# A change to a kernel

A Trainium2 kernel in raw Bass. Each change is traced through the code before it is run; then its result is given, and at the end why.

## The inputs

From the reference program:

~~~python
D_MODEL = 1024
BATCH = 1
SEQ = 512
DEPTH = 1
D_CONV = D_MODEL
CONV_WIDTH = 3
N_HEADS = 16
HEAD_DIM = 64
D_ATTN = N_HEADS * HEAD_DIM
ATTN_PATTERNS = ((128, 1), (512, 4), (2048, 16))
QB = 128
IN_COLS = 4 * D_CONV + 4 * D_ATTN + 2 * D_MODEL
EPS = 1e-6
NEG_INF = -1e30
FORCE_SCORE = 1e9
ROPE_THETA = 500000.0
Q_BLOCK = 128
A_HEADS = 8
A_KV_HEADS = 2
A_HEAD_DIM = 64
A_ROPE_DIM = A_HEAD_DIM // 4
CMP_LEN = 32
CMP_STRIDE = 16
CMP_HIDDEN = 256
SLC_LEN = 64
SLC_TOPK = 16
WINDOW = 512
A_WIDTH = A_HEADS * A_HEAD_DIM
A_KV_WIDTH = A_KV_HEADS * A_HEAD_DIM
B_HEADS = 8
Q_LORA = 256
KV_LORA = 128
B_NOPE = 64
B_ROPE = 32
B_V = 64
B_QK = B_NOPE + B_ROPE
B_WIDTH = B_HEADS * B_V
MIX_WIDTH = A_WIDTH + B_WIDTH
IN_SIZES = (A_WIDTH, A_KV_WIDTH, A_KV_WIDTH, A_KV_WIDTH, A_KV_WIDTH, A_KV_WIDTH, A_KV_WIDTH,
            3 * A_HEADS, Q_LORA, KV_LORA, B_ROPE)
IN_WIDTH = sum(IN_SIZES)
P_HEADS = 8
N_KEYS = 128
N_EXPERTS = N_KEYS * N_KEYS
P_KEY_DIM = 256
P_TOPK = 16
def setup_inputs(seed=0):
    out = dict(first_inputs(seed))
    for name, value in second_inputs(seed + 1).items():
        if name != "x":
            out[name + "_2"] = value
    return out
def setup_inputs(seed=0):
    import zlib
    import numpy as np
    out = dict(_drawn_inputs(seed))
    spreads = {}
    factors = {'norm_g': 3.433,
     'b_merge': 8.0,
     'norm1_gain_2': 3.031,
     'nsa_q_gain_2': 8.0,
     'nsa_kc_gain_2': 8.0,
     'nsa_ks_gain_2': 8.0,
     'nsa_kw_gain_2': 8.0,
     'mla_q_lora_gain_2': 5.789,
     'mla_kv_lora_gain_2': 5.125,
     'mla_q_gain_2': 6.065,
     'mla_k_gain_2': 5.643,
     'out_gain_a_2': 5.417,
     'out_gain_b_2': 5.332,
     'norm2_gain_2': 8.0,
     'peer_w_q_2': 5.375,
     'peer_sub_keys_2': 5.353,
     'peer_u_2': 5.925,
     'peer_v_2': 5.339}
    for name, (base, spread) in spreads.items():
        noise = np.random.default_rng([zlib.crc32(name.encode()), seed]).standard_normal(out[name].shape)
        drawn = base * np.exp(spread * noise) if base else spread * noise
        out[name] = __import__('jax').numpy.asarray(drawn.astype(out[name].dtype))
    for name, factor in factors.items():
        out[name] = (out[name] * factor).astype(out[name].dtype)
    return out
~~~

## The kernel

This version passes the check below. Parts that the changes do not touch are left out, as marked.

~~~python
from contextlib import ExitStack
import concourse.bass as bass
import numpy as np
from concourse import mybir
F32 = mybir.dt.float32
F32R = mybir.dt.float32r
I32 = mybir.dt.int32
U32 = mybir.dt.uint32
ALU = mybir.AluOpType
ACT = mybir.ActivationFunctionType
AX = mybir.AxisListType.X
P = 128
T = 512
TT = T // P
D = 1024
KC = D // P
EPS = 1e-6
NEG = -1e30
LOWEST = -3e38
J_A = 0
J_B = J_A + 64
J_C = J_B + 32
J_D = J_C + 8
J_E = J_D + 14
J_F = J_E + 8
# ... lines 26 to 34 left out
RING = 4
AHEAD = 2
N_CMP = 31
# ... lines 38 to 42 left out
QBANK = [(0, 0), (0, 128), (1, 0), (2, 0)]
# ... lines 44 to 46 left out
def _consts():
    parts, at = [], 0
    def put(name, a):
        nonlocal at
        a = np.asarray(a, np.float32)
        full = np.zeros((P, a.shape[1]), np.float32)
        full[: a.shape[0]] = a
        CONST[name] = (at, at + a.shape[1])
        at += a.shape[1]
        parts.append(full)
# ... lines 57 to 80 left out
    f_b[80:96] = inv_b
# ... lines 82 to 87 stand in the diff
    t = p[:, None, None] + P * np.arange(TT)[None, :, None]
    put("cmp_mask", np.where(end[None, None, :] <= t, 0.0, NEG).reshape(P, -1))
# ... lines 90 to 101 left out
N_GAIN = 121
class Job:
    def __init__(self, m, i=0, per=RING):
        assert per % RING == 0
        self.n = i * per + m
        self.turn = i * (per // RING) + m // RING
        self.slot = m % RING
        self.parts = (m, i, per)
    def ahead(self, by=AHEAD):
        m, i, per = self.parts
        return Job(m + by, i, per)
def two_layer_kernel(nc, tiles, x_t, consts, gains, alibi, positions, cmp_w1, cmp_w2, w_uq, w_ukv,
                     sub_keys, gates_dram, acts_dram, out):
    ctx = ExitStack()
    with ctx:
        def sem(name):
            return ctx.enter_context(nc.semaphore(name))
        KB = 1024
        base = nc.sbuf_base if isinstance(nc.sbuf_base, int) else 0
        base = (base + 63) // 64 * 64
        def at(name, place, shape, dt=F32):
            return nc.alloc_sbuf_tensor_at(name, shape, dt, offset=base + int(place))
# ... lines 124 to 127 left out
        res = at("res", 48 * KB, [P, KC, T])
        act_hi = at("act_hi", 64 * KB, [P, KC, T], F32R)
        act_lo = at("act_lo", 80 * KB, [P, KC, T], F32R)
# ... lines 131 to 142 left out
        neg_half = cols("neg_half", 64)
        ms = cols("ms", 64)
        rstd = cols("rstd", 64)
# ... lines 146 to 163 left out
        R = (place + 31) // 32 * 32
# ... lines 165 to 175 left out
        bias = at("bias", A0 + 26 * KB, [P, 2, T])
# ... lines 177 to 179 left out
        mg_hi = at("mg_hi", A0, [P, KC, T], F32R)
        mg_lo = at("mg_lo", A0 + 16 * KB, [P, KC, T], F32R)
        tg = at("tg", A0 + 32 * KB, [P, 2, T])
# ... lines 183 to 189 stand in the diff
        krg = at("krg", R + 38 * KB, [P, T])
# ... lines 191 to 214 left out
        probT2 = at("probT2", R + 60 * KB, [P, 2, TT, T])
# ... lines 216 to 222 stand in the diff
        ssb = at("ssb", R, [P, 16, P])
# ... lines 224 to 244 left out
        bank = [ctx.enter_context(nc.psum_tensor(f"bank{i}", [P, T], F32)) for i in range(8)]
        def k(name, rows=slice(0, P), cols=None):
            a, b = CONST[name]
            return con[rows, a:b] if cols is None else con[rows, a + cols.start:a + cols.stop]
        def g(name, j=0, rows=slice(0, P)):
# ... lines 250 to 256 stand in the diff
        job_done = sem("job_done")
# ... lines 258 to 263 stand in the diff
        scores_made, scores_masked, negmax_made = sem("scores_made"), sem("scores_masked"), sem("negmax_made")
        probs_exp, inv_made, probs_scaled = sem("probs_exp"), sem("inv_made"), sem("probs_scaled")
        probs_turned, turned_copied, heads_mixed = sem("probs_turned"), sem("turned_copied"), sem("heads_mixed")
        conv_step, zc_tanh, za_tanh = sem("conv_step"), sem("zc_tanh"), sem("za_tanh")
        yc_made, ya_made, ychi_made, yahi_made, y_split = (sem(s) for s in ("yc_made", "ya_made", "ychi_made", "yahi_made", "y_split"))
        merged, mghi_made, mg_split = sem("merged"), sem("mghi_made"), sem("mg_split")
# ... lines 270 to 273 left out
        def S(name):
            if name not in NS:
                NS[name] = sem(name)
            return NS[name]
# ... lines 278 to 285 left out
        def multiply(pe, j, hi, lo, before=None):
            pe.wait_ge(lo_made, j.n + 1 + RING)
            pe.wait_ge(taken[j.slot], j.turn + 1)
            for kc in range(KC):
                w = slice(kc * P, (kc + 1) * P)
                wh, wl = whi[:, j.slot, w], wlo[:, j.slot, w]
                if before:
                    before(kc)
                pe.matmul(bank[j.slot][:, :], wh, hi[:, kc, :], start=(kc == 0), stop=False)
                pe.matmul(bank[j.slot][:, :], wh, lo[:, kc, :], start=False, stop=False)
                last = pe.matmul(bank[j.slot][:, :], wl, hi[:, kc, :], start=False, stop=(kc == KC - 1))
            last.then_inc(job_done, 1)
        def result_of(eng, j):
            eng.wait_ge(job_done, j.n + 1 + RING)
        def was_taken(eng, j):
            eng.wait_ge(taken[j.slot], j.turn + 2)
        PASSES = []
        for c in range(4):
            for grp in range(2):
                rows = slice(64 * grp, 64 * grp + 64)
                for b in range(2):
                    PASSES.append(dict(
                        q=qh[rows, c, :], k=ksw[rows, b, :], v=[vtb[:, b, kb, rows] for kb in range(TT)],
                        rows=rows, rq=(rq_a, 2 * c + grp), gate=(c + 4 * grp, 1 + b), first=(b == 0), last=False,
                        head=2 * c + grp if b else None, chunk=c, group=grp, opens=(b == 0 and grp == 0),
                        closes=(b == 1 and grp == 1)))
        for h in range(8):
            rows = slice(64 * (h % 2), 64 * (h % 2) + 64)
            PASSES.append(dict(
# ... lines 315 to 321 stand in the diff
        def pass_scores(pe, p):
            x = PASSES[p]
            if p:
                pe.wait_ge(S("p_masked"), 4 * p)
# ... lines 326 to 357 left out
        def pass_mix(pe, p):
            x = PASSES[p]
            rows = x["rows"]
            pe.wait_ge(S("p_copied"), 4 * p + 4)
            if x["opens"] and x["chunk"]:
                pe.wait_ge(S("o_taken"), x["chunk"])
            for kb in range(TT):
                last = pe.matmul(bank[6][rows, kb * P:T], x["v"][kb], probT2[:, p % 2, kb, kb * P:T],
                                 start=(x["first"] and kb == 0), stop=(x["last"] and kb == TT - 1))
            if x["head"] is not None:
                pe.wait_ge(S("c_copied"), x["head"] + 1)
                grp = x["group"]
                last = pe.matmul(bank[6][rows, :], vcs[0:N_CMP, 64 * grp:64 * grp + 64], cprobT[0:N_CMP, :],
                                 start=False, stop=True)
            last.then_inc(S("p_mixed"), 1)
# ... lines 373 to 401 left out
        def _(pool):
            pool.dma_start(con[:, :], consts).then_inc(const_landed, 16)
            pool.dma_start(gain[:, :], gains).then_inc(const_landed, 16)
# ... lines 405 to 440 stand in the diff
                    .then_inc(S(f"wg_landed{slot}"), 16)
# ... lines 442 to 456 left out
            with pool.Fori(0, GROUPS // 2 - 1) as g2:
                for slot in range(2):
                    pool.wait_ge(S("gated"), g2 * 16 + 8 * (slot + 1))
                    load_gates(g2 * 2 + (2 + slot), slot)
                    result_of(pool, Job(J_V + GJ * slot + GJ - 1, g2, 2 * GJ))
# ... lines 462 to 484 stand in the diff
                for qt in range(TT):
                    b, col = QBANK[qt]
                    pe.matmul(bank[4 + b][:, col:col + QW[qt]], qT[rows, qt * P:(qt + 1) * P],
                              kT[rows, 0:QW[qt]], start=True, stop=True).then_inc(scores_made, 1)
# ... lines 489 to 534 left out
            with pe.Fori(0, 4) as i:
                for m in range(8):
# ... lines 537 to 554 stand in the diff
                    last = pe.transpose(bank[4 + b][:, tt * P:(tt + 1) * P], vsw[:, b, tt * P:(tt + 1) * P], ident)
# ... lines 556 to 578 left out
            for kv in range(2):
                rows = slice(64 * kv, 64 * kv + 64)
                for half in range(2):
                    for l in range(CMP_LEN):
                        last = pe.matmul(bank[kv][:, 62 * half:62 * half + 62], w1s[rows, l, half * P:(half + 1) * P],
# ... lines 584 to 590 stand in the diff
                                     diag[:, 4 * (u % 2) + tt, :], start=True, stop=True)
                last.then_inc(row_made, 1)
            def rotate(r_, rows, w, x):
                if r_ >= 2:
                    pe.wait_ge(S("rot_used"), r_ - 1)
                pe.matmul(bank[4 + r_ % 2][rows, :], w, x, start=True, stop=True).then_inc(S("rot_made"), 1)
# ... lines 597 to 616 left out
            for grp in range(2):
                for half in range(2):
                    last = pe.matmul(bank[3][0:N_CMP, 64 + 64 * grp:128 + 64 * grp],
                                     hid[:, 2 + half, grp * N_CMP:(grp + 1) * N_CMP], w2s[:, 1, half, :],
                                     start=(half == 0), stop=(half == 1))
            last.then_inc(S("kc_made"), 1)
            pe.wait_ge(S("kc_copied"), 3)
            pe.matmul(bank[7][0:N_CMP, 96:98], kc_sq[:, :], halves, start=True, stop=True).then_inc(ssq_made, 1)
# ... lines 625 to 631 stand in the diff
            last.then_inc(row_made, 1)
            pe.wait_ge(S("kc_normed"), 1)
            pe.matmul(bank[3][:, 320:320 + N_CMP], k("rot64"), kcr[:, :], start=True, stop=True).then_inc(S("kc_rot"), 1)
# ... lines 635 to 651 left out
            def product_sums(p):
                pe.wait_ge(S("prod_taken"), p + 1)
# ... lines 654 to 660 stand in the diff
                    product_sums(p - 1)
# ... lines 662 to 676 left out
            for p in range(len(PASSES)):
                if p + 2 < len(PASSES):
                    pass_scores(pe, p + 2)
# ... lines 680 to 713 stand in the diff
                for hc in range(16):
                    last = pe.matmul(bank[4 + hc // 4][:, (hc % 4) * P:(hc % 4 + 1) * P],
# ... lines 716 to 722 stand in the diff
# ... lines 723 to 751 left out
            with pe.Fori(0, GROUPS // 2) as g2:
                for slot in range(2):
                    for dc in range(KC):
                        def part_split(kc):
                            if dc == 0:
                                pe.wait_ge(S("h_split"), g2 * 16 + (8 * slot + kc + 1))
                        multiply(pe, Job(J_V + GJ * slot + dc, g2, 2 * GJ), h_hi[:, slot, :, :],
# ... lines 759 to 773 stand in the diff
# ... lines 774 to 823 left out
            with act.Fori(0, 4) as i:
                def J(m):
                    return Job(J_B + m, i, 8)
                for h in range(2):
# ... lines 828 to 838 left out
                    act.activation(mg_hi[:, bass.ds(i * 2 + h, 1), :], m1[:, :], ACT.Copy,
                                   scale=0.5).then_inc(mghi_made, 1)
            for m in range(8):
                make_hi(act, Job(J_C + m).ahead())
                was_taken(act, Job(J_C + m))
# ... lines 844 to 852 stand in the diff
                act.activation(dst, src, ACT.Square).then_inc(sm, 1)
            make_hi(act, Job(J_D).ahead())
            for j in range(2):
# ... lines 856 to 859 left out
                act.activation(rope[:, 2 * j, :], angle_abs[:, j, :], ACT.Sin, scale=-1.0,
                               bias=k("half_pi")).then_inc(S("rope_made"), 1)
            act.wait_ge(S("rope_made"), 6)
            for m in range(14):
                j = Job(J_D + m)
# ... lines 865 to 870 stand in the diff
                    copy(cqr[:, m, :], b[:, :], part)
                    square(sqc[:, m, :], b[:, :], tk)
# ... lines 873 to 897 left out
            square(kc_sq[:, :], bank[3][:, 0:N_CMP], S("kc_copied"))
            copy(vcs[0:N_CMP, :], bank[3][0:N_CMP, 64:192], S("kc_copied"))
            for p in range(20):
# ... lines 901 to 907 stand in the diff
# ... lines 908 to 932 left out
            def pass_copy(p):
# ... lines 934 to 941 left out
                if x["head"] is not None:
# ... lines 943 to 945 left out
                    copy(cprobT[0:N_CMP, :], bank[7][0:N_CMP, :], S("c_copied"))
            def pass_out(p):
                x = PASSES[p]
# ... lines 949 to 954 stand in the diff
                if p + 1 < len(PASSES):
                    pass_exp(p + 1)
# ... lines 957 to 966 stand in the diff
            for m in range(8):
# ... lines 968 to 973 stand in the diff
            for m in range(16):
                j = Job(J_F + m)
# ... lines 976 to 988 left out
            def scale_routes(tt):
# ... lines 990 to 992 left out
                for h in range(8):
                    act.activation(ssb[:, 2 * h:2 * h + 2, :],
                                   bank[4 + h // 2][:, (h % 2) * 256:(h % 2) * 256 + 256].rearrange("p (a n) -> p a n", a=2),
                                   ACT.Copy, scale=rstd[:, tt * 8 + h:tt * 8 + h + 1]).then_inc(S("routes_scaled"), 1)
            def copy_selection(tt):
                act.wait_ge(S("sel_turned"), tt + 1)
                copy(selT[:, :, tt * P:(tt + 1) * P], bank[4][:, 0:3 * P].rearrange("p (n t) -> p n t", n=3),
# ... lines 1000 to 1009 stand in the diff
# ... lines 1010 to 1069 left out
        def _(dve):
# ... lines 1071 to 1073 left out
            dve.sem_inc(mg_split, 1)
# ... lines 1075 to 1101 stand in the diff
                dve.memset(waited[:, e:e + 1], 0.0)
                for qt in range(TT):
                    b, col = QBANK[qt]
# ... lines 1105 to 1170 left out
            with dve.Fori(0, 4) as i:
                def J(m):
                    return Job(J_B + m, i, 8)
                for h in range(2):
# ... lines 1175 to 1191 left out
                    dve.scalar_tensor_tensor(out=mg_lo[:, chunk, :], in0=m1[:, :], scalar=0.5,
                                             in1=mg_hi[:, chunk, :].bitcast(F32), op0=ALU.mult,
                                             op1=ALU.subtract).then_inc(mg_split, 1)
            for m in range(8):
                make_lo(dve, Job(J_C + m).ahead())
                j = Job(J_C + m)
                result_of(dve, j)
# ... lines 1199 to 1229 stand in the diff
            def angles():
# ... lines 1231 to 1253 left out
            for m in range(14):
                make_lo(dve, Job(J_D + m).ahead())
                if m == 7:
                    for grp in range(2):
                        was_taken(dve, Job(J_D + 4 + grp))
                        src = kvc[:, grp, :]
                        src = bass.AP(tensor=src.tensor, offset=src.offset,
                                      ap=[list(src.ap[0]), [1, CMP_LEN], [CMP_STRIDE, N_CMP]])
                        pos = gain[:, GAIN["pos"]:GAIN["pos"] + CMP_LEN].unsqueeze(2).broadcast_to((P, CMP_LEN, N_CMP))
                        dve.tensor_tensor(kp[:, :, grp * N_CMP:(grp + 1) * N_CMP], src, pos, ALU.add)\
# ... lines 1264 to 1293 stand in the diff
            def apply_rope(r_, x, rows=slice(0, P), table=0):
# ... lines 1295 to 1300 left out
                dve.tensor_tensor(x, x, rope[rows, 2 * table, :], ALU.mult).then_inc(S("rope_half"), 1)
                dve.wait_ge(S("rope_half"), r_ + 1)
                dve.tensor_tensor(x, x, tmp, ALU.add).then_inc(S("roped"), 1)
            for c in range(4):
# ... lines 1305 to 1324 stand in the diff
            apply_rope(5, ksw[:, 1, :])
# ... lines 1326 to 1330 left out
            dve.tensor_tensor(kc_tmp[:, :], bank[3][:, 320:320 + N_CMP], at_ends(1), ALU.mult).then_inc(S("kc_step"), 1)
            dve.tensor_tensor(kcr[:, :], kcr[:, :], at_ends(0), ALU.mult).then_inc(S("kc_step"), 1)
            dve.wait_ge(S("kc_step"), 2)
            dve.tensor_tensor(kcr[:, :], kcr[:, :], kc_tmp[:, :], ALU.add).then_inc(S("kc_roped"), 1)
            r96 = slice(64, 96)
            dve.wait_ge(S("kr_squared"), 2)
# ... lines 1337 to 1347 stand in the diff
            for h in range(9):
# ... lines 1349 to 1355 stand in the diff
            causal, cmask = k("causal"), k("cmp_mask")
            def pass_mask(p):
                x, s3 = PASSES[p], 4 * (p % 3)
                for qt in range(TT):
                    b, col = QBANK[qt]
# ... lines 1361 to 1420 left out
            for p in range(len(PASSES)):
# ... lines 1422 to 1464 stand in the diff
            def then(ins):
                q[0] += 1
                ins.then_inc(step, 1)
                dve.wait_ge(step, q[0])
# ... lines 1469 to 1613 left out
    q, kc, vc, ks, vs, kw, vw, gt, cq, ckv, kr = (w2[:, cut[j]:cut[j + 1]] for j in range(11))
# ... lines 1615 to 1628 left out
    gains = np.zeros((P, N_GAIN), np.float32)
    def put(name, v):
        gains[:v.shape[0], GAIN[name]:GAIN[name] + v.shape[1]] = v
# ... lines 1632 to 1673 left out
~~~

## The check

Each version is built for the chip and then run in the instruction-level simulator with its race detector on. The run must end, and the outputs must be finite and agree with the reference within bounds. A version can fail by a data race, a semaphore race, a deadlock, NaN or inf, wrong values, a read of memory that it has not written, or a refusal by the build. The simulator fills memory that was never written with NaN and refuses most reads of bytes that still belong to an earlier tile.

## Change 1, to the kernel above

~~~diff
--- before.py
+++ after.py
@@ -82,6 +82,7 @@
     put("freq", np.stack([f_a, f_b], 1))
     put("valid", (p[:, None] >= CMP_LEN - 1))
     put("half_pi", np.full((P, 1), np.pi / 2))
+    put("eps", np.full((P, 1), EPS))
     delta = p[:, None] + (T - P) - np.arange(T)[None, :]
     put("causal", np.where(delta >= 0, 0.0, NEG))
     end = np.arange(N_CMP) * CMP_STRIDE + CMP_LEN - 1
@@ -183,7 +184,9 @@
         sq = at("sq", R, [P, KC, T])
         sq2 = at("sq2", R + 16 * KB, [P, KC, T])
         hg = at("hg", R + 32 * KB, [P, KC, T])
+        xn = at("xn", R, [P, KC, T])
         diag = at("diag", R + 86 * KB, [P, 8, P])
+        rrow = at("rrow", R + 86 * KB, [P, 2, T])
         w1s = at("w1s", R, [P, CMP_LEN, 256])
         cqr = at("cqr", R + 32 * KB, [P, 2, T])
         ckvr = at("ckvr", R + 36 * KB, [P, T])
@@ -216,7 +219,7 @@
         cprobT = at("cprobT", R + 76 * KB, [P, T])
         o_a = at("o_a", R + 33 * KB, [P, 4, T])
         o_b = at("o_b", R + 90 * KB, [P, 4, T])
-        sqo = at("sqo", R + 60 * KB, [P, 8, T])
+        sqo = at("sqo", R + 78 * KB, [P, 4, T])
         pq = at("pq", R + 32 * KB, [P, 16, T])
         sqf = at("sqf", R + 64 * KB, [P, 16, T])
         subk = at("subk", R + 16 * KB, [P, 16, P])
@@ -250,7 +253,7 @@
             a = GAIN[name] + j
             return gain[rows, a:a + 1]
         ident, ones = k("ident"), k("ones")
-        const_landed, x_landed = sem("const_landed"), sem("x_landed")
+        const_landed, x_landed = sem("const_landed"), [sem(f"x_landed{i}") for i in range(4)]
         raw_landed = [sem(f"raw_landed{i}") for i in range(RING)]
         hi_made = sem("hi_made")
         lo_made = sem("lo_made")
@@ -258,6 +261,7 @@
         taken = [sem(f"taken{i}") for i in range(RING)]
         setup_done, halfb_made = sem("setup_done"), sem("halfb_made")
         sq_made, ssq_made, ms_made, rstd_made = (sem(s) for s in ("sq_made", "ssq_made", "ms_made", "rstd_made"))
+        sums_made, roots_made, rrow_made = (sem(s) for s in ("sums_made", "roots_made", "rrow_made"))
         diag_made, row_made, normed, hi_act, lo_act = (sem(s) for s in ("diag_made", "row_made", "normed", "hi_act", "lo_act"))
         v_turned, vtok_copied = sem("v_turned"), sem("vtok_copied")
         bias_landed = [sem("bias_landed0"), sem("bias_landed1")]
@@ -315,7 +319,6 @@
                 q=mq[0:96, h, :], k=mk[0:96, h, :], v=[mv[:, kb, 64 * h:64 * h + 64] for kb in range(TT)],
                 rows=rows, rq=(rq_b, h), gate=None, first=True, last=True, head=None, chunk=4 + h // 2,
                 opens=(h % 2 == 0), closes=(h % 2 == 1)))
-        DIAG_O = 12 + 24 + 2 + 32
         def rq_col(x, tt):
             t, h = x["rq"]
             return t[:, tt * 8 + h:tt * 8 + h + 1]
@@ -405,36 +408,28 @@
             pool.memset(neg_half[:, :], -0.5).then_inc(setup_done, 1)
             pool.memset(prod[:, 0:2], 0.0).then_inc(setup_done, 1)
             pool.wait_ge(setup_done, 2)
-            pool.wait_ge(ms_made, 1)
-            pool.tensor_tensor(rstd[:, 0:4], ms[:, 0:4], neg_half[:, 0:4], ALU.pow).then_inc(rstd_made, 1)
             with pool.Fori(0, KC) as c:
                 for e in range(2):
                     pool.wait_ge(scores_masked, c * 8 + 1)
                     pool.dma_start(bias[:, e, :], alibi[bass.ds(c * 2 + e, 1), :, :]).then_inc(bias_landed[e], 16)
-            pool.wait_ge(ms_made, 2)
-            pool.tensor_tensor(rstd[:, 0:4], ms[:, 0:4], neg_half[:, 0:4], ALU.pow).then_inc(rstd_made, 1)
-            pool.wait_ge(ms_made, 3)
-            pool.tensor_tensor(rstd[:, 4:8], ms[:, 4:8], neg_half[:, 0:4], ALU.pow).then_inc(rstd_made, 1)
             def power(n_ms, n, rows=P, view=None):
                 pool.wait_ge(ms_made, n_ms)
                 view = view or (lambda t: t[0:rows, 0:n])
                 pool.tensor_tensor(view(rstd), view(ms), view(neg_half), ALU.pow).then_inc(rstd_made, 1)
-            pool.wait_ge(job_done, J_C + RING)
+            pool.wait_ge(job_done, J_C + 1 + RING)
             pool.dma_start(pos_i[:, :], positions.broadcast_to((P, T))).then_inc(S("pos_landed"), 16)
             pool.dma_start(w2s[:, :, :, :], cmp_w2).then_inc(S("w2_landed"), 16)
             pool.wait_ge(job_done, J_D + 1 + RING)
             pool.dma_start(w1s[:, :, :], cmp_w1).then_inc(S("w1_landed"), 16)
-            power(6, 14, view=lambda t: t[:, 0:64].rearrange("p (t n) -> p t n", t=TT)[:, :, 0:14])
-            power(7, 2, rows=N_CMP)
+            power(3, 14, view=lambda t: t[:, 0:64].rearrange("p (t n) -> p t n", t=TT)[:, :, 0:14])
+            power(4, 2, rows=N_CMP)
             pool.wait_ge(S("hidden_made"), 2)
             pool.dma_start(wuq[:, :, :], w_uq).then_inc(S("wuq_landed"), 16)
             pool.dma_start(wukv[:, :, :, :], w_ukv).then_inc(S("wukv_landed"), 16)
-            power(8, 64)
-            power(9, 8)
-            power(10, 4)
+            power(5, 64)
             pool.wait_ge(job_done, J_F + 1 + RING)
             pool.dma_start(subk[:, :, :], sub_keys).then_inc(S("subk_landed"), 16)
-            power(11, 32)
+            power(6, 32)
             def load_gates(grp, slot):
                 pool.dma_start(wg[:, slot, :, :, :].rearrange("p b j t -> p b (j t)"),
                                gates_dram[:, :, bass.ds(grp * GJ, GJ), :].rearrange("b p j t -> p b (j t)"))\
@@ -462,23 +457,16 @@
                     load_acts(g2 * 2 + (2 + slot), slot)
         @block.tensor
         def _(pe):
-            def sums_of_squares(b, col, squares, n=KC):
-                for tt in range(TT):
-                    for kc in range(n):
-                        last = pe.matmul(bank[b][:, col + tt:col + tt + 1], squares[:, kc, tt * P:(tt + 1) * P],
-                                         ones[:, 0:1], start=(kc == 0), stop=(kc == n - 1))
-                return last
-            def row_of(b, slot):
-                for tt in range(TT):
-                    last = pe.matmul(bank[b][:, tt * P:(tt + 1) * P], ones, diag[:, slot + tt, :],
-                                     start=True, stop=True)
-                return last
+            def add_squares(b, squares, first=False, last=False):
+                return pe.matmul(bank[b][:, :], ones, squares, start=first, stop=last)
+            def chunk_normed(before):
+                return lambda kc: pe.wait_ge(lo_act, before + kc + 1)
             pe.sem_inc(job_done, RING)
             pe.wait_ge(const_landed, 32)
-            pe.wait_ge(sq_made, KC)
-            sums_of_squares(4, 0, sq).then_inc(ssq_made, 1)
-            pe.wait_ge(diag_made, 4)
-            row_of(5, 0).then_inc(row_made, 1)
+            for kc in range(KC):
+                pe.wait_ge(sq_made, kc + 1)
+                last = add_squares(4, sq[:, kc, :], kc == 0, kc == KC - 1)
+            last.then_inc(sums_made, 1)
             pe.wait_ge(lo_act, KC)
             def scores(c, e):
                 rows = slice(64 * e, 64 * e + 64)
@@ -537,18 +525,17 @@
                     hi, lo = ((act_hi, act_lo), (yc_hi, yc_lo), (act_hi, act_lo), (ya_hi, ya_lo))[m % 4]
                     multiply(pe, Job(J_B + m, i, 8), hi, lo)
             pe.wait_ge(mg_split, KC + 1)
-            for m in range(8):
-                multiply(pe, Job(J_C + m), mg_hi, mg_lo)
-            pe.wait_ge(sq_made, KC + 2 * KC)
-            sums_of_squares(4, 0, sq)
-            sums_of_squares(4, 4, sq2).then_inc(ssq_made, 1)
-            pe.wait_ge(diag_made, 8)
-            row_of(5, 0).then_inc(row_made, 1)
-            pe.wait_ge(diag_made, 12)
-            row_of(6, 4).then_inc(row_made, 1)
-            pe.wait_ge(lo_act, 2 * KC)
+            for m in range(9):
+                if m < 8:
+                    multiply(pe, Job(J_C + m), mg_hi, mg_lo)
+                if m:
+                    pe.wait_ge(sq_made, KC + 2 * m)
+                    s1 = add_squares(4, sq[:, m - 1, :], m == 1, m == 8)
+                    s2 = add_squares(5, sq2[:, m - 1, :], m == 1, m == 8)
+            s1.then_inc(sums_made, 1)
+            s2.then_inc(sums_made, 1)
             for m in range(14):
-                multiply(pe, Job(J_D + m), act_hi, act_lo)
+                multiply(pe, Job(J_D + m), act_hi, act_lo, chunk_normed(KC) if m == 0 else None)
             for b in range(2):
                 was_taken(pe, Job(J_D + 8 + b))
                 for tt in range(TT):
@@ -584,7 +571,7 @@
                                          kp[rows, l, :], start=(l == 0), stop=(l == CMP_LEN - 1))
                 last.then_inc(S("hidden_made"), 1)
             def row_unit(u, b, rows):
-                pe.wait_ge(diag_made, 12 + 4 * (u + 1) + (2 if u >= 6 else 0))
+                pe.wait_ge(diag_made, 4 * (u + 1) + (2 if u >= 6 else 0))
                 n = rows.stop - rows.start
                 for tt in range(TT):
                     last = pe.matmul(bank[b][rows, tt * P:(tt + 1) * P], ones[:, 0:n],
@@ -625,7 +612,7 @@
             pe.wait_ge(S("kw_normed"), 2)
             rotate(4, all_, k("rot64"), ksw[:, 0, :])
             rotate(5, all_, k("rot64"), ksw[:, 1, :])
-            pe.wait_ge(diag_made, 38)
+            pe.wait_ge(diag_made, 26)
             for grp in range(2):
                 last = pe.matmul(bank[3][64 * grp:64 * grp + 64, 256:256 + N_CMP], ones[0:N_CMP, 0:64],
                                  diag[0:N_CMP, grp, 0:N_CMP], start=True, stop=True)
@@ -654,7 +641,7 @@
                 for tt in range(TT):
                     last = pe.matmul(bank[7][:, 128 + tt * 16 + p:129 + tt * 16 + p],
                                      sqb[0:96, p % 2, tt * P:(tt + 1) * P], ones[0:96, 0:1], start=True, stop=True)
-                last.then_inc(S("sums_made"), 1)
+                last.then_inc(S("mla_sums_made"), 1)
             for p in range(20):
                 product(p)
                 if 1 <= p <= 16:
@@ -680,34 +667,37 @@
                 pass_turn(pe, p)
                 if p:
                     pass_mix(pe, p - 1)
-            pass_mix(pe, len(PASSES) - 1)
-            pe.wait_ge(S("o_squared"), 8)
-            sums_of_squares(0, 0, sqo[:, 0:4, :], 4)
-            sums_of_squares(0, 4, sqo[:, 4:8, :], 4).then_inc(ssq_made, 1)
-            pe.wait_ge(diag_made, DIAG_O + 4)
-            row_of(4, 0).then_inc(row_made, 1)
-            pe.wait_ge(diag_made, DIAG_O + 8)
-            row_of(5, 4).then_inc(row_made, 1)
-            pe.wait_ge(lo_act, 3 * KC)
-            for m in range(8):
-                multiply(pe, Job(J_E + m), act_hi, act_lo)
-            pe.wait_ge(sq_made, 4 * KC)
-            sums_of_squares(4, 0, sq).then_inc(ssq_made, 1)
-            pe.wait_ge(diag_made, DIAG_O + 12)
-            row_of(5, 0).then_inc(row_made, 1)
-            pe.wait_ge(lo_act, 4 * KC)
+                if p == 18:
+                    pe.wait_ge(S("o_squared"), 4)
+                    for c in range(4):
+                        last = add_squares(7, sqo[:, c, :], c == 0, c == 3)
+                    last.then_inc(sums_made, 1)
+            pe.wait_ge(S("p_masked"), 4 * len(PASSES))
+            for c in range(4):
+                if c == 3:
+                    pass_mix(pe, len(PASSES) - 1)
+                pe.wait_ge(S("o_squared"), 5 + c)
+                last = add_squares(0, sqo[:, c, :], c == 0, c == 3)
+            last.then_inc(sums_made, 1)
+            for m in range(9):
+                if m < 8:
+                    if m == 0:
+                        pe.wait_ge(roots_made, 5)
+                    multiply(pe, Job(J_E + m), act_hi, act_lo, chunk_normed(2 * KC) if m == 0 else None)
+                if m:
+                    pe.wait_ge(sq_made, 3 * KC + m)
+                    last = add_squares(4, sq[:, m - 1, :], m == 1, m == 8)
+            last.then_inc(sums_made, 1)
             for m in range(16):
-                multiply(pe, Job(J_F + m), act_hi, act_lo)
+                multiply(pe, Job(J_F + m), act_hi, act_lo, chunk_normed(3 * KC) if m == 0 else None)
             def u_job(n):
                 multiply(pe, Job(J_U + n), act_hi, act_lo)
             u_job(0)
-            was_taken(pe, Job(J_F + 15))
+            pe.wait_ge(S("halves_added"), 8)
             for h in range(8):
                 for tt in range(TT):
-                    for half in range(2):
-                        last = pe.matmul(bank[7][:, tt * 8 + h:tt * 8 + h + 1],
-                                         sqf[:, 2 * h + half, tt * P:(tt + 1) * P], ones[:, 0:1],
-                                         start=(half == 0), stop=(half == 1))
+                    last = pe.matmul(bank[7][:, tt * 8 + h:tt * 8 + h + 1],
+                                     sqf[:, 2 * h, tt * P:(tt + 1) * P], ones[:, 0:1], start=True, stop=True)
             last.then_inc(ssq_made, 1)
             u_job(1)
             def routes(tt):
@@ -716,7 +706,7 @@
                                      pq[:, hc, tt * P:(tt + 1) * P], subk[:, hc, :], start=True, stop=True)
                 last.then_inc(S("routes_made"), 1)
             pe.wait_ge(S("subk_landed"), 16)
-            pe.wait_ge(ms_made, 11)
+            pe.wait_ge(ms_made, 6)
             routes(0)
             u_job(2)
             u_job(3)
@@ -759,15 +749,22 @@
                                  h_lo[:, slot, :, :], part_split)
         @block.scalar
         def _(act):
-            act.dma_start(res[:, :, :], x_t).then_inc(x_landed, 16)
+            for i in range(4):
+                act.dma_start(res[:, 2 * i:2 * i + 2, :], x_t[:, 2 * i:2 * i + 2, :]).then_inc(x_landed[i], 16)
             for b in range(RING):
                 act.sem_inc(taken[b], 1)
             act.sem_inc(turned_copied, 1)
-            act.wait_ge(x_landed, 16)
             for kc in range(KC):
+                act.wait_ge(x_landed[kc // 2], 16)
                 act.activation(sq[:, kc, :], res[:, kc, :], ACT.Square).then_inc(sq_made, 1)
             for m in range(AHEAD):
                 make_hi(act, Job(m))
+            def root(n, slot, b, width):
+                act.wait_ge(sums_made, n)
+                act.activation(rrow[:, slot, :], bank[b][:, :], ACT.Sqrt, scale=1.0 / width, bias=k("eps"))\
+                    .then_inc(roots_made, 1)
+            act.wait_ge(const_landed, 32)
+            root(1, 0, 4, D)
             for kc in range(KC):
                 act.wait_ge(normed, kc + 1)
                 act.activation(act_hi[:, kc, :], hg[:, kc, :], ACT.Copy).then_inc(hi_act, 1)
@@ -844,9 +841,12 @@
                 act.activation(sq[:, m, :], res[:, m, :], ACT.Square).then_inc(sq_made, 1)
                 act.wait_ge(hg_made, m + 1)
                 act.activation(sq2[:, m, :], hg[:, m, :], ACT.Square).then_inc(sq_made, 1)
+            act.wait_ge(S("h1_mean"), 2)
+            act.activation(rrow[:, 1, :], rrow[:, 1, :], ACT.Sqrt).then_inc(roots_made, 1)
+            root(2, 0, 4, D)
             for kc in range(KC):
                 act.wait_ge(normed, KC + kc + 1)
-                act.activation(act_hi[:, kc, :], hg[:, kc, :], ACT.Copy).then_inc(hi_act, 1)
+                act.activation(act_hi[:, kc, :], xn[:, kc, :], ACT.Copy).then_inc(hi_act, 1)
             def copy(dst, src, sm, scale=1.0):
                 act.activation(dst, src, ACT.Copy, scale=scale).then_inc(sm, 1)
             def square(dst, src, sm):
@@ -865,6 +865,8 @@
                 if m:
                     make_hi(act, j.ahead())
                 result_of(act, j)
+                if m == 0:
+                    act.wait_ge(S("h1_made"), KC)
                 b, tk = bank[j.slot], taken[j.slot]
                 part = S("part_copied")
                 if m < 2:
@@ -901,7 +903,7 @@
                 act.wait_ge(S("prod_made"), p + 1)
                 b = bank[p % 2]
                 if 2 <= p < 16:
-                    act.wait_ge(S("sums_made"), p - 1)
+                    act.wait_ge(S("mla_sums_made"), p - 1)
                 if p < 8:
                     copy(mq[0:96, p, :], b[0:96, :], S("prod_copied"), g("mq", 0, slice(0, 96)))
                     square(sqb[0:96, p % 2, :], b[0:96, :], S("prod_taken"))
@@ -949,6 +951,9 @@
                 if x["closes"]:
                     act.wait_ge(S("p_mixed"), p + 1)
                     c = x["chunk"]
+                    if c == 4:
+                        act.wait_ge(sums_made, 4)
+                    square(sqo[:, c % 4, :], bank[6][:, :], S("o_squared"))
                     copy(o_a[:, c, :] if c < 4 else o_b[:, c - 4, :], bank[6][:, :], S("o_taken"))
             pass_exp(0)
             for p in range(len(PASSES)):
@@ -957,10 +962,10 @@
                 if p >= 2:
                     pass_out(p - 2)
                 pass_copy(p)
+                if p == 19:
+                    root(4, 0, 7, 512)
             pass_out(len(PASSES) - 1)
-            act.wait_ge(S("o_taken"), 8)
-            for c in range(8):
-                square(sqo[:, c, :], o_a[:, c, :] if c < 4 else o_b[:, c - 4, :], S("o_squared"))
+            root(5, 1, 0, 512)
             for c in range(8):
                 act.wait_ge(normed, 2 * KC + c + 1)
                 copy(act_hi[:, c, :], o_a[:, c, :] if c < 4 else o_b[:, c - 4, :], hi_act)
@@ -968,6 +973,7 @@
                 make_hi(act, Job(J_E + m).ahead())
                 was_taken(act, Job(J_E + m))
                 square(sq[:, m, :], res[:, m, :], sq_made)
+            root(6, 0, 4, D)
             for c in range(8):
                 act.wait_ge(normed, 3 * KC + c + 1)
                 copy(act_hi[:, c, :], hg[:, c, :], hi_act)
@@ -1000,10 +1006,10 @@
                      S("sel_copied"))
             for slot in range(RING):
                 act.sem_inc(acts_stored[slot], 16)
-            act.wait_ge(ssq_made, 7)
+            act.wait_ge(ssq_made, 3)
             u_job(0)
             u_job(1)
-            act.wait_ge(rstd_made, 9)
+            act.wait_ge(rstd_made, 4)
             scale_routes(0)
             u_job(2)
             u_job(3)
@@ -1075,27 +1081,26 @@
             dve.wait_ge(const_landed, 32)
             dve.tensor_scalar(half_b[:, :], gain[:, GAIN["b_merge"]:GAIN["b_merge"] + 16], 0.5, None,
                               ALU.mult).then_inc(halfb_made, 1)
-            def make_ms(b, col, to, width, step):
-                dve.tensor_scalar(ms[:, to:to + 4], bank[b][:, col:col + 4], 1.0 / width, EPS,
-                                  ALU.mult, ALU.add).then_inc(ms_made, 1)
-            def diagonals(slot, col):
-                for tt in range(TT):
-                    dve.tensor_scalar(diag[:, slot + tt, :], ident, rstd[:, col + tt:col + tt + 1], None,
-                                      ALU.mult).then_inc(diag_made, 1)
-            dve.wait_ge(ssq_made, 1)
-            make_ms(4, 0, 0, D, 1)
+            def invert(n, slot):
+                dve.wait_ge(roots_made, n)
+                dve.reciprocal(rrow[:, slot, :], rrow[:, slot, :]).then_inc(rrow_made, 1)
+                dve.wait_ge(rrow_made, n)
+            def split_activations(src, gains, slot, before, first=0, stages=8):
+                for kc in range(first, first + stages + 1):
+                    if kc < first + stages:
+                        x, to = src(kc)
+                        dve.scalar_tensor_tensor(out=to, in0=x, scalar=g(gains, kc), in1=rrow[:, slot, :],
+                                                 op0=ALU.mult, op1=ALU.mult).then_inc(normed, 1)
+                    if kc > first:
+                        make_act_lo(src(kc - 1)[1], before, kc - 1)
+            def make_act_lo(x, before, kc):
+                dve.wait_ge(hi_act, before + kc + 1)
+                dve.tensor_tensor(act_lo[:, kc, :], x, act_hi[:, kc, :].bitcast(F32), ALU.subtract)\
+                    .then_inc(lo_act, 1)
             for m in range(AHEAD):
                 make_lo(dve, Job(m))
-            dve.wait_ge(rstd_made, 1)
-            diagonals(0, 0)
-            dve.wait_ge(row_made, 1)
-            for kc in range(KC):
-                dve.scalar_tensor_tensor(out=hg[:, kc, :], in0=res[:, kc, :], scalar=g("norm_g", kc),
-                                         in1=bank[5][:, :], op0=ALU.mult, op1=ALU.mult).then_inc(normed, 1)
-            for kc in range(KC):
-                dve.wait_ge(hi_act, kc + 1)
-                dve.tensor_tensor(act_lo[:, kc, :], hg[:, kc, :], act_hi[:, kc, :].bitcast(F32),
-                                  ALU.subtract).then_inc(lo_act, 1)
+            invert(1, 0)
+            split_activations(lambda kc: (res[:, kc, :], hg[:, kc, :]), "norm_g", 0, 0)
             def mask_scores(c, e):
                 dve.wait_ge(bias_landed[e], (c + 1) * 16)
                 dve.wait_ge(scores_made, c * 8 + 4 * e + 4)
@@ -1199,31 +1204,16 @@
                 dve.tensor_tensor(res[:, m, :], res[:, m, :], bank[j.slot][:, :], ALU.add).then_inc(taken[j.slot], 1)
                 was_taken(dve, j)
                 dve.tensor_scalar(hg[:, m, :], res[:, m, :], g("final_g", m), None, ALU.mult).then_inc(hg_made, 1)
-            dve.wait_ge(ssq_made, 2)
-            make_ms(4, 0, 0, D, 1)
-            dve.wait_ge(rstd_made, 2)
-            diagonals(0, 0)
-            step = sem("norm_step")
-            dve.tensor_tensor(ms[:, 8:12], rstd[:, 0:4], rstd[:, 0:4], ALU.mult).then_inc(step, 1)
-            dve.wait_ge(step, 1)
-            dve.tensor_tensor(ms[:, 4:8], ms[:, 8:12], bank[4][:, 4:8], ALU.mult).then_inc(step, 1)
-            dve.wait_ge(step, 2)
-            dve.tensor_scalar(ms[:, 4:8], ms[:, 4:8], 1.0 / D, EPS, ALU.mult, ALU.add).then_inc(ms_made, 1)
-            dve.wait_ge(rstd_made, 3)
-            dve.tensor_tensor(rstd[:, 8:12], rstd[:, 0:4], rstd[:, 4:8], ALU.mult).then_inc(step, 1)
-            dve.wait_ge(step, 3)
-            diagonals(4, 8)
-            dve.wait_ge(row_made, 2)
+            dve.wait_ge(sums_made, 3)
+            dve.tensor_scalar(rrow[:, 1, :], bank[4][:, :], EPS / D, EPS * EPS, ALU.mult, ALU.add).then_inc(S("h1_mean"), 1)
+            dve.wait_ge(S("h1_mean"), 1)
+            dve.scalar_tensor_tensor(out=rrow[:, 1, :], in0=bank[5][:, :], scalar=1.0 / D, in1=rrow[:, 1, :],
+                                     op0=ALU.mult, op1=ALU.add).then_inc(S("h1_mean"), 1)
+            invert(2, 1)
+            split_activations(lambda kc: (hg[:, kc, :], xn[:, kc, :]), "norm1", 1, KC)
+            invert(3, 0)
             for kc in range(KC):
-                dve.tensor_tensor(res[:, kc, :], hg[:, kc, :], bank[5][:, :], ALU.mult).then_inc(step, 1)
-            dve.wait_ge(row_made, 3)
-            for kc in range(KC):
-                dve.scalar_tensor_tensor(out=hg[:, kc, :], in0=hg[:, kc, :], scalar=g("norm1", kc),
-                                         in1=bank[6][:, :], op0=ALU.mult, op1=ALU.mult).then_inc(normed, 1)
-            for kc in range(KC):
-                dve.wait_ge(hi_act, KC + kc + 1)
-                dve.tensor_tensor(act_lo[:, kc, :], hg[:, kc, :], act_hi[:, kc, :].bitcast(F32),
-                                  ALU.subtract).then_inc(lo_act, 1)
+                dve.tensor_tensor(res[:, kc, :], hg[:, kc, :], rrow[:, 0, :], ALU.mult).then_inc(S("h1_made"), 1)
             MAGIC = 1.5 * 2.0 ** 23
             TWO_PI = (6.28125, 0.0019350051879882812, 3.0198386e-07)
             v = S("angle_step")
@@ -1264,30 +1254,30 @@
                             .then_inc(S("kp_made"), 1)
             dve.wait_ge(S("gates_turned"), 1)
             dve.tensor_scalar(gate[:, :], bank[6][:, 0:TT * 24], 0.5, 0.5, ALU.mult, ALU.add).then_inc(S("gates_made"), 1)
-            dve.wait_ge(ssq_made, 3)
+            dve.wait_ge(ssq_made, 1)
             def by_tile(t, a, b):
                 return t.rearrange("p (t n) -> p t n", t=TT)[:, :, a:b]
             for a, b, width in ((0, 12, 64), (12, 13, 256), (13, 14, 128)):
                 dve.tensor_scalar(by_tile(ms[:, 0:64], a, b), by_tile(bank[7][:, 0:64], a, b), 1.0 / width, EPS,
                                   ALU.mult, ALU.add).then_inc(ms_made, 1)
-            dve.wait_ge(rstd_made, 4)
+            dve.wait_ge(rstd_made, 1)
             dve.tensor_scalar(by_tile(rq_a[:, :], 0, 8), by_tile(rstd[:, 0:64], 0, 8), SCALE_A, None,
                               ALU.mult).then_inc(S("rq_made"), 1)
             DCOL = [12, 13, 8, 9, 10, 11]
             def diag_unit(u, col, per=16):
                 if u >= 2:
-                    dve.wait_ge(row_made, 3 + u - 1 + (u > 6))
+                    dve.wait_ge(row_made, u - 1 + (u > 6))
                 for tt in range(TT):
                     dve.tensor_scalar(diag[:, 4 * (u % 2) + tt, :], ident, rstd[:, tt * per + col:tt * per + col + 1],
                                       None, ALU.mult).then_inc(diag_made, 1)
             diag_unit(0, 12)
             diag_unit(1, 13)
-            dve.wait_ge(row_made, 4)
+            dve.wait_ge(row_made, 1)
             for c in range(2):
                 dve.scalar_tensor_tensor(out=cqr[:, c, :], in0=cqr[:, c, :], scalar=g("cq", c), in1=bank[6][:, :],
                                          op0=ALU.mult, op1=ALU.mult).then_inc(S("latents"), 1)
             diag_unit(2, 8)
-            dve.wait_ge(row_made, 5)
+            dve.wait_ge(row_made, 2)
             dve.scalar_tensor_tensor(out=ckvr[:, :], in0=ckvr[:, :], scalar=g("ckv"), in1=bank[2][:, :],
                                      op0=ALU.mult, op1=ALU.mult).then_inc(S("latents"), 1)
             diag_unit(3, 9)
@@ -1305,20 +1295,20 @@
                 apply_rope(c, qh[:, c, :])
             diag_unit(4, 10)
             diag_unit(5, 11)
-            dve.wait_ge(row_made, 7)
+            dve.wait_ge(row_made, 4)
             dve.scalar_tensor_tensor(out=ksw[:, 0, :], in0=ksw[:, 0, :], scalar=g("ks"), in1=bank[6][:, :],
                                      op0=ALU.mult, op1=ALU.mult).then_inc(S("kw_normed"), 1)
-            dve.wait_ge(row_made, 9)
+            dve.wait_ge(row_made, 6)
             dve.scalar_tensor_tensor(out=ksw[:, 1, :], in0=ksw[:, 1, :], scalar=g("kw"), in1=bank[2][:, :],
                                      op0=ALU.mult, op1=ALU.mult).then_inc(S("kw_normed"), 1)
-            dve.wait_ge(ssq_made, 4)
+            dve.wait_ge(ssq_made, 2)
             dve.tensor_scalar(ms[0:N_CMP, 0:2], bank[7][0:N_CMP, 96:98], 1.0 / 64, EPS, ALU.mult, ALU.add)\
                 .then_inc(ms_made, 1)
-            dve.wait_ge(rstd_made, 5)
+            dve.wait_ge(rstd_made, 2)
             for grp in range(2):
                 dve.tensor_scalar(diag[0:N_CMP, grp, 0:N_CMP], k("ident", slice(0, N_CMP), slice(0, N_CMP)),
                                   rstd[0:N_CMP, grp:grp + 1], None, ALU.mult).then_inc(diag_made, 1)
-            dve.wait_ge(row_made, 10)
+            dve.wait_ge(row_made, 7)
             dve.scalar_tensor_tensor(out=kcr[:, :], in0=kcr[:, :], scalar=g("kc"), in1=bank[3][:, 256:256 + N_CMP],
                                      op0=ALU.mult, op1=ALU.mult).then_inc(S("kc_normed"), 1)
             apply_rope(4, ksw[:, 0, :])
@@ -1337,11 +1327,11 @@
             dve.tensor_scalar(krg[r96, :], krg[r96, :], g("mk", 0, r96), None, ALU.mult).then_inc(S("kr_scaled"), 1)
             dve.wait_ge(S("kr_scaled"), 1)
             apply_rope(6, krg[r96, :], r96, 1)
-            dve.wait_ge(S("sums_made"), 16)
+            dve.wait_ge(S("mla_sums_made"), 16)
             dve.tensor_scalar(ms[:, 0:64], bank[7][:, 128:192], 1.0 / 96, EPS, ALU.mult, ALU.add).then_inc(ms_made, 1)
             for h in range(8):
                 apply_rope(7 + h, mq[r96, h, :], r96, 1)
-            dve.wait_ge(rstd_made, 6)
+            dve.wait_ge(rstd_made, 3)
             dve.tensor_scalar(by_tile(rq_b[:, :], 0, 8), by_tile(rstd[:, 0:64], 0, 8), SCALE_B, None,
                               ALU.mult).then_inc(S("rq_made"), 1)
             dve.wait_ge(S("kr_spread"), 1)
@@ -1349,7 +1339,7 @@
                 if h < 8:
                     diag_unit(6 + h, 8 + h)
                 if h:
-                    dve.wait_ge(row_made, 10 + h)
+                    dve.wait_ge(row_made, 7 + h)
                     dve.tensor_tensor(mk[0:96, h - 1, :], mk[0:96, h - 1, :], bank[2 + (h - 1) % 2][0:96, :], ALU.mult)\
                         .then_inc(S("mk_normed"), 1)
             dve.wait_ge(S("rq_made"), 2)
@@ -1422,43 +1412,36 @@
                 pass_scale(p)
                 if p + 2 < len(PASSES):
                     pass_mask(p + 2)
-            dve.wait_ge(ssq_made, 5)
-            dve.tensor_scalar(ms[:, 0:8], bank[0][:, 0:8], 1.0 / 512, EPS, ALU.mult, ALU.add).then_inc(ms_made, 1)
-            dve.wait_ge(rstd_made, 7)
-            diagonals(0, 0)
-            diagonals(4, 4)
-            for c in range(8):
-                dve.wait_ge(row_made, 19 + c // 4)
-                x = o_a[:, c, :] if c < 4 else o_b[:, c - 4, :]
-                dve.scalar_tensor_tensor(out=x, in0=x, scalar=g("out", c), in1=bank[4 + c // 4][:, :],
-                                         op0=ALU.mult, op1=ALU.mult).then_inc(normed, 1)
-            for c in range(8):
-                dve.wait_ge(hi_act, 2 * KC + c + 1)
-                dve.tensor_tensor(act_lo[:, c, :], o_a[:, c, :] if c < 4 else o_b[:, c - 4, :],
-                                  act_hi[:, c, :].bitcast(F32), ALU.subtract).then_inc(lo_act, 1)
+                if p == 21:
+                    invert(4, 0)
+                    for c in range(4):
+                        dve.scalar_tensor_tensor(out=o_a[:, c, :], in0=o_a[:, c, :], scalar=g("out", c),
+                                                 in1=rrow[:, 0, :], op0=ALU.mult, op1=ALU.mult).then_inc(normed, 1)
+            for c in range(4):
+                make_act_lo(o_a[:, c, :], 2 * KC, c)
+            invert(5, 1)
+            split_activations(lambda kc: (o_b[:, kc - 4, :], o_b[:, kc - 4, :]), "out", 1, 2 * KC, 4, 4)
             for m in range(8):
                 j = Job(J_E + m)
                 make_lo(dve, j.ahead())
                 result_of(dve, j)
                 dve.tensor_tensor(res[:, m, :], res[:, m, :], bank[j.slot][:, :], ALU.add).then_inc(taken[j.slot], 1)
-            dve.wait_ge(ssq_made, 6)
-            make_ms(4, 0, 0, D, 1)
-            dve.wait_ge(rstd_made, 8)
-            diagonals(0, 0)
-            dve.wait_ge(row_made, 21)
-            for c in range(KC):
-                dve.scalar_tensor_tensor(out=hg[:, c, :], in0=res[:, c, :], scalar=g("norm2", c), in1=bank[5][:, :],
-                                         op0=ALU.mult, op1=ALU.mult).then_inc(normed, 1)
-            for c in range(KC):
-                dve.wait_ge(hi_act, 3 * KC + c + 1)
-                dve.tensor_tensor(act_lo[:, c, :], hg[:, c, :], act_hi[:, c, :].bitcast(F32),
-                                  ALU.subtract).then_inc(lo_act, 1)
+            def add_halves(h):
+                was_taken(dve, Job(J_F + 2 * h + 1))
+                was_taken(dve, Job(J_F + 2 * h))
+                dve.tensor_tensor(sqf[:, 2 * h, :], sqf[:, 2 * h, :], sqf[:, 2 * h + 1, :], ALU.add)\
+                    .then_inc(S("halves_added"), 1)
+            invert(6, 0)
+            split_activations(lambda kc: (res[:, kc, :], hg[:, kc, :]), "norm2", 0, 3 * KC)
             for m in range(16):
                 make_lo(dve, Job(J_F + m).ahead())
+                if m % 2 and m > 2:
+                    add_halves((m - 3) // 2)
             def u_job(n):
                 make_lo(dve, Job(J_U + n).ahead())
+            add_halves(7)
             u_job(0)
-            dve.wait_ge(ssq_made, 7)
+            dve.wait_ge(ssq_made, 3)
             dve.tensor_scalar(ms[:, 0:32], bank[7][:, 0:32], 1.0 / 256, EPS, ALU.mult, ALU.add).then_inc(ms_made, 1)
             q = [0]
             step = S("route_step")
~~~

### Trace

1. Hunks in order.
- Consts: column `eps`.
- SBUF: `xn` at R, over `sq`; `rrow` [P,2,T] at R+86 KB, over `diag`; `sqo` shrinks to [P,4,T] at R+78 KB.
- Semaphores: `x_landed` becomes four; new `sums_made`, `roots_made`, `rrow_made`; `DIAG_O` goes.
- Pool: five powers go; `pos_i` waits `job_done` J_C+1+RING; `ms_made` renumbered.
- PE: `add_squares` into banks 4, 5, 7, 0; `chunk_normed` waits; `diag_made` down 12; `mla_sums_made`; single matmuls on `sqf[:, 2*h]`.
- ACT: four x loads; `root` (Sqrt); `h1_made` wait; squares in `pass_out`.
- DVE: `invert`, `split_activations`, `h1_mean`, `add_halves`; waits renumbered.

2. Counts.
- `sums_made`: 1 first norm, 2 and 3 (s1, s2), 4 (p==18), 5, 6. `roots_made` and `rrow_made` reach 1..6 in the order root(1), Sqrt of slot 1, root(2), root(4), root(5), root(6), against `invert` 1..6 with slots 0,1,0,0,1,0. These agree.
- `ssq_made`: removed increments were old 1, 2, 5, 6, so 3→1, 4→2, 7→3.
- `ms_made` loses old 1,2,3,9,10: 6→3, 7→4, 8→5, 11→6. `rstd_made`: 4→1, 5→2, 6→3, 9→4.
- `row_made` loses three early increments: 4→1, 10+h→7+h. `diag_made` loses twelve: 38→26. All match the diff.

3. Legality. `add_squares` writes [128,512] fp32, one bank. `root` is ACT reading PSUM, with `k("eps")` a [P,1] pointer behind `act.wait_ge(const_landed, 32)`. The `h1_mean` instructions take one PSUM tensor each. `rrow` spans 86–90 KB, inside the footprint of `diag`; `sqo` ends at 86 KB.

4. First norm. `sq[:, kc]` follows `x_landed[kc // 2]`; PE waits `sq_made` kc+1; root(1) waits `sums_made` 1; `invert(1, 0)` waits `roots_made` 1 and its own `rrow_made` 1. For kc=0..8 DVE writes `hg[:, kc]`, then for kc≥1 waits `hi_act` kc, which ACT raises after `normed` kc. No cycle; `normed`, `lo_act` end at 8.

5. Second norm, arithmetic. With h1 = hg·r1, the old row was r1·r2 = 1/sqrt(S2/D + eps·S1/D + eps²). The code forms `EPS / D`·bank4 + `EPS * EPS`, adds bank5/D, then Sqrt and reciprocal. Equal.

6. Does `xn` overwrite `sq` too early? PE reads `sq` and `sq2` through m=8 (`sq_made` 8+16=24). DVE writes `xn` after `dve.wait_ge(sums_made, 3)`. The Trainium skill, "TensorE: Matmul & The Clock Gate", states that matmuls complete in program order, so value 3 covers every read.

7. Bank 4 in the second norm: do ACT and DVE collide? DVE reads it at `h1_mean` step 1; ACT's root(2) comes after `act.wait_ge(S("h1_mean"), 2)`. Ordered. The s1/s2 groups sit in banks 4 and 5 while jobs use banks 0–3, so no `start` clears another group.

8. Are the `res` rewrites ordered? `res = hg·rrow0` follows `invert(3, 0)`; ACT's squares of `res` are covered by `sq_made` → `sums_made` 3. ACT's job m=0 copy waits `h1_made` 8 before `cqr` (R+32 KB, over `hg`) is written. Cycle check: `h1_made` needs `roots_made` 3, issued by ACT before the copy loop, and precedes DVE's J_D `make_lo` loop. PE's job J_D needs `lo_made` from the J_C loop and `lo_act` 9..16. Free of cycles. `w1s` over `xn` and `sq2` waits `job_done` J_D+1+RING, and that job waited `lo_act` 16, after the last `xn` read.

9. `pos_i` now loads after job J_C, which followed `mg_split`. Its placement is in lines left out.

10. `rrow` over `diag` during attention. root(4) writes 86–88 KB after `sums_made` 4. The last `row_unit` matmuls read `diag` earlier on PE, so program-order completion covers them; DVE's last `diag` write was waited by those matmuls. The first `diag_unit` writes come after `rstd_made` 1, downstream of the J_D copies and so of `h1_made` 8.

11. `sqo` at 78–86 KB. Chunks close at p=3,7,11,15 (a) and 17,19,21,23 (b). ACT iteration p issues `pass_out(p - 2)` under `if p >= 2`; the lines between iteration end and `pass_out(len(PASSES) - 1)` show only pass 23, while iteration 23 handles pass 21; pass 22 does not close, so all eight closes occur. `o_squared` 4 arises in ACT iteration 17; PE waits for it in iteration 18, after `pass_mix(17)`. The c==4 square (iteration 19) waits `sums_made` 4, which covers PE's reads of all four slots. Whether another attention buffer lives at 78–86 KB is in lines 191–214, left out.

12. Bank 7 at p==18. `pass_copy` copies `cprobT` from bank 7 for heads up to p=15; `pass_mix(15)` waited `c_copied` 8 before this. Other users of bank 7 within passes are not printed. root(4) reads it in iteration 19.

13. Bank 6 release. The square now precedes the copy, and only the copy raises `o_taken`. For c=7 nothing rewrites bank 6 soon. For others PE's opening `pass_mix` waits `o_taken` chunk, not `o_squared`. The Trainium skill, "PSUM — Partial Sum Buffer", gives ScalarE's queue as strict FIFO; the copy's completion follows an earlier read-only access on the same queue. For chunk 4, PE's order is `pass_mix(16)` in iteration 17, before `o_squared` 4 is waited, so this rests on that FIFO alone.

14. `o_a` and `o_b` reads. The removed `act.wait_ge(S("o_taken"), 8)` ordered the copies before the squares, and through `ssq_made` before DVE's scaling. What orders them now? `o_a`: DVE scales after `invert(4, 0)`. `pass_mix(16)` waited `o_taken` 4 on PE before `sums_made` 4, then root(4), `roots_made` 4. Closed. `o_b`: `pass_mix(22)` opens chunk 7 and waits `o_taken` 7, covering `o_b[:, 0..2]`. `o_b[:, 3]` is written by the copy in `pass_out(23)`, raising `o_taken` 8. No printed line waits for 8. DVE reads `o_b[:, 3]` at kc=7 after `invert(5, 1)`, that is `roots_made` 5. Chain: square → `o_squared` 8 → PE → `sums_made` 5 → root(5). The copy is off this chain, but root(5) is issued on ACT after it, and its increment fires at completion on the same FIFO queue. The cross-engine wait on a later ACT instruction covers the earlier copy if ACT completes in order; the Trainium skill does not say more than strict FIFO.

15. Bank 0 tail. PE waits `p_masked` 96 before writing bank 0; `QBANK` banks 0–2 hold scores and DVE's mask is the printed reader. root(5) reads bank 0, and `pe.wait_ge(roots_made, 5)` holds job J_E back. `o_squared` 5..7 arise by ACT iteration 23, needing `p_mixed` 22 only; 8 follows `pass_mix(23)`. No cycle. `invert(4, 0)` at DVE p=21 needs ACT iteration 19 only.

16. Tail. root(6) overwrites slot 0 after `sums_made` 6, downstream of `lo_act` 24. `add_halves` h=0..6 at m=3..15, then 7; PE waits 8. Halves add before the partition sum, same total. `was_taken` covers the `sqf` writes if the square raises `taken`; those lines are left out.

17. Weighing. Counts agree, no cycle appears, the arithmetic holds. The riskiest accesses are DVE's read of `o_b[:, 3]`, closed by `dve.wait_ge(roots_made, n)` at 5 through ACT's queue order, and bank 6's rewrite behind `o_taken`. A data race there, or at the unseen neighbours of `sqo`, is the possible fault; none is certain. The forecast is a pass.

Verdict before the run: it passes the check (chance of passing: 62 in 100).

### Result

The version passed the check.

## Why change 1 passed

A near version failed with a data race:

~~~text
RaceCondition: Single-core race (core 0)
WRITE(w2s_77) without proper synchronization with prior op WRITE(m1_71) which is DVE instruction #471, but this WRITE is only synchronized with DVE instructions through #470. The current op is SDMA packets on SWDGE queue 0 (qPoolDynamic) engines 0,1,2,3,4,5,6,7,8,9,10,11,12,13,14,15 (#19 on engine 0).
[cut]
~~~

From that version to this one:

~~~diff
--- before.py
+++ after.py
@@ -320,5 +320,4 @@
                 rows=rows, rq=(rq_b, h), gate=None, first=True, last=True, head=None, chunk=4 + h // 2,
                 opens=(h % 2 == 0), closes=(h % 2 == 1)))
-        DIAG_O = 12 + 24 + 2 + 32
         def rq_col(x, tt):
             t, h = x["rq"]
@@ -418,5 +417,5 @@
                 view = view or (lambda t: t[0:rows, 0:n])
                 pool.tensor_tensor(view(rstd), view(ms), view(neg_half), ALU.pow).then_inc(rstd_made, 1)
-            pool.wait_ge(job_done, J_C + RING)
+            pool.wait_ge(job_done, J_C + 1 + RING)
             pool.dma_start(pos_i[:, :], positions.broadcast_to((P, T))).then_inc(S("pos_landed"), 16)
             pool.dma_start(w2s[:, :, :, :], cmp_w2).then_inc(S("w2_landed"), 16)
@@ -843,7 +842,7 @@
                 act.wait_ge(hg_made, m + 1)
                 act.activation(sq2[:, m, :], hg[:, m, :], ACT.Square).then_inc(sq_made, 1)
-            root(2, 0, 4, D)
             act.wait_ge(S("h1_mean"), 2)
             act.activation(rrow[:, 1, :], rrow[:, 1, :], ACT.Sqrt).then_inc(roots_made, 1)
+            root(2, 0, 4, D)
             for kc in range(KC):
                 act.wait_ge(normed, KC + kc + 1)
@@ -1211,7 +1210,5 @@
             dve.scalar_tensor_tensor(out=rrow[:, 1, :], in0=bank[5][:, :], scalar=1.0 / D, in1=rrow[:, 1, :],
                                      op0=ALU.mult, op1=ALU.add).then_inc(S("h1_mean"), 1)
-            dve.wait_ge(roots_made, 3)
-            dve.reciprocal(rrow[:, 1, :], rrow[:, 1, :]).then_inc(rrow_made, 1)
-            dve.wait_ge(rrow_made, 2)
+            invert(2, 1)
             split_activations(lambda kc: (hg[:, kc, :], xn[:, kc, :]), "norm1", 1, KC)
             invert(3, 0)
~~~

The easiest place to break was the `w2s` load. The change deletes `pool.wait_ge(ms_made, 2)` and `pool.wait_ge(ms_made, 3)`. In the passing kernel these stood ahead of `pool.wait_ge(job_done, J_C + RING)` and held Pool until after all eight J_C jobs.

By the code, `job_done` starts at RING and job n raises it to n+1+RING. With J_C = 96, the value 100 means that job 95, the last J_B job, has finished. DVE's closing work on `m1` is not covered by that. The near version kept 100, and the message shows the result: the `w2s` DMA was synchronized with DVE through #470, while #471 writes `m1`. That is likely the first of the two `m1` writes in DVE's last J_B half. The overlap of `w2s` and `m1` comes from the message; their placement is not printed.

`pool.wait_ge(job_done, J_C + 1 + RING)` waits for 101, job 96. PE issues that job behind `pe.wait_ge(mg_split, KC + 1)`, value 9: one initial increment plus eight from the `mg_lo` instructions, which read `m1`.

The deciding rule is the message's: a DMA write must be synchronized with every earlier access to its bytes by the other engines, here by a semaphore chain from DVE. The Trainium skill, "DMA: Bandwidth & Descriptors", agrees that DMA engines do not wait on semaphores; the issuing sequencer does.

The trace in hindsight. The forecast was right. Its ranking missed the risk that the near run shows. Step 9 gave the closing chain, job J_C behind `mg_split`, but for `pos_i` alone; it named neither `w2s`, `m1` nor the deleted `ms_made` waits.

Step 4 is false in "For kc=0..8 DVE writes `hg[:, kc]`": the guard `kc < first + stages` limits the writes to kc=0..7.

Steps 9, 11, 12 and 16 rested on left-out lines; step 15 guessed the score banks from `QBANK`. The detector reported nothing for `sqo`'s neighbours, for bank 6 behind `o_taken`, or for the `o_b[:, 3]` read, all present in this version. ACT's completion order on the chip, on which steps 13 and 14 rest, is not run.

To carry over. When a change deletes work from a queue that also issues DMAs, list the waits deleted with it and recheck each later DMA into reused SBUF bytes against the waits that remain. Turn a `job_done` count into its job number, and check that this job follows the last access to those bytes by the other engines.
